# A change to a kernel

A Trainium2 kernel in raw Bass. Each change is traced through the code before it is run; then its result is given, and at the end why.

## The inputs

From the reference program:

~~~python
D_MODEL = 1024
BATCH = 1
SEQ = 256
DEPTH = 1
MEM_LEN = 256
EPS = 1e-6
D_FF = 2816
FFN_RES_WEIGHT = 0.5
CONV_A_WIDTH = D_MODEL
CONV_A_K = 3
SSM_D_INNER = 2 * D_MODEL
SSM_HEAD_DIM = 64
SSM_HEADS = SSM_D_INNER // SSM_HEAD_DIM
SSM_GROUPS = 4
SSM_STATE = 128
SSM_CONV_K = 4
SSM_CHUNK = 128
SSM_CONV_CH = SSM_D_INNER + 2 * SSM_GROUPS * SSM_STATE
XATTN_HEADS = 4
XATTN_HEAD_DIM = D_MODEL // XATTN_HEADS
XATTN_SCALE = 1.0 / math.sqrt(XATTN_HEAD_DIM)
IN_SIZES = (CONV_A_WIDTH, CONV_A_WIDTH, CONV_A_WIDTH,
            SSM_D_INNER, SSM_CONV_CH, SSM_HEADS,
            D_MODEL, D_MODEL)
D_IN_PROJ = sum(IN_SIZES)
IN_SPLITS = tuple(int(v) for v in np.cumsum(IN_SIZES)[:-1])
DEPTH_2 = 2
N_A_LAYERS = DEPTH_2 // 2
N_B_LAYERS = DEPTH_2 - N_A_LAYERS
GDN_HEADS = 6
GDN_DK = 128
GDN_DV = 128
GDN_QK_W = GDN_HEADS * GDN_DK
GDN_V_W = GDN_HEADS * GDN_DV
CONV_K = 4
CHUNK = 64
SWA_HEADS = 12
SWA_KV_HEADS = 2
SWA_DH = 64
SWA_GROUP = SWA_HEADS // SWA_KV_HEADS
def setup_inputs(seed=0):
    out = dict(first_inputs(seed))
    for name, value in second_inputs(seed + 1).items():
        if name != "x":
            out[name + "_2"] = value
    return out
def setup_inputs(seed=0):
    import zlib
    import numpy as np
    out = dict(_drawn_inputs(seed))
    spreads = {}
    factors = {'ffn1_norm': 3.738,
     'ssm_conv_b': 3.065,
     'ssm_d': 6.445,
     'ssm_norm': 4.315,
     'xattn_norm': 8.0,
     'mem_norm': 8.0,
     'ffn2_norm': 6.115,
     'ln_mix_2': 3.074,
     'ln_ffn_2': 2.882,
     'ln_mem_2': 8.0,
     'gdn_norm_2': 5.333,
     'swa_sinks_2': 43.401,
     'ln_kv_2': 8.0}
    for name, (base, spread) in spreads.items():
        noise = np.random.default_rng([zlib.crc32(name.encode()), seed]).standard_normal(out[name].shape)
        drawn = base * np.exp(spread * noise) if base else spread * noise
        out[name] = jnp.asarray(drawn.astype(out[name].dtype))
    for name, factor in factors.items():
        out[name] = (out[name] * factor).astype(out[name].dtype)
    return out
~~~

## The kernel

This version passes the check below. Parts that the changes do not touch are left out, as marked.

~~~python
from contextlib import ExitStack
import numpy as np
import concourse.bass as bass
from concourse import mybir
F32 = mybir.dt.float32
F32R = mybir.dt.float32r
I32 = mybir.dt.int32
ALU = mybir.AluOpType
ACT = mybir.ActivationFunctionType
AX = mybir.AxisListType
P = 128
S = 256
D = 1024
KT = D // P
# ... lines 15 to 18 left out
PLAN = [
# ... lines 20 to 26 left out
    ("q1", 3), ("mq1", 1), ("wo1", 4), ("ffn3_up", 22), ("ffn3_down", 11),
]
C0 = {}
NCHUNK = 0
for _name, _n in PLAN:
# ... lines 32 to 46 stand in the diff
PIECES, P0, G0, A0 = [], {}, {}, {}
# ... lines 48 to 61 stand in the diff
RAW, HI = 10, 6
NHG = 8
# ... lines 64 to 85 left out
U0 = {}
_u = 0
for _name, _n in SMALL:
    U0[_name] = _u
# ... lines 90 to 98 left out
for _name, _n in [(g, 8) for g in GAINS] + [
        ("conv_a", 24), ("ssm_conv", 96), ("ssm_conv_b", 24), ("ssm_d", 16), ("ssm_norm", 16),
        ("dt_bias", 1), ("a_log", 1), ("gdn_conv", 72), ("gdn_norm", 1), ("gdn_dt_bias", 1),
        ("gdn_a_log", 1), ("sinks", 12), ("inv_freq", 1), ("eps", 1)]:
# ... lines 103 to 105 left out
UPDATES = ["ffn0_down", "mix", "xo", "ffn1_down", "final", "wo0", "ffn2_down", "wo1", "ffn3_down"]
NORM = {
# ... lines 108 to 111 left out
STAT = {"ffn0": 0}
for _i, _name in enumerate(NORM):
    STAT[_name] = _i + 1
TURN = {n: i for i, n in enumerate([n for n in NORM if n != "final"])}
SPL = {n: i for i, n in enumerate(["ffn0", "mix", "xattn", "ffn1", "mix_a", "ffn2", "kv", "mix_b", "ffn3"])}
S0 = {}
# ... lines 118 to 124 stand in the diff
    ctx = ExitStack()
    with ctx:
        at = [(nc.sbuf_base + 31) // 32 * 32]
        names = [0]
        def place(name, shape, dt, kb):
            names[0] += 1
            return nc.alloc_sbuf_tensor_at(f"{name}_{names[0]}", shape, dt, offset=at[0] + int(kb * 1024))
        raw = place("raw", [P, RAW, 1024], F32, 0)
        w_lo = place("w_lo", [P, RAW, 1024], F32R, 0)
        w_hi = place("w_hi", [P, HI, 1024], F32R, 40)
# ... lines 135 to 140 stand in the diff
        WB = HB + 44
        CB = WB + 68
        ident = place("ident", [P, P], F32, CB)
        ones = place("ones", [P, P], F32, CB + 0.5)
        tri = place("tri", [P, 384], F32, CB + 1)
        par = place("par", [P, NPAR], F32, CB + 2.5)
        rs = place("rs", [P, S], F32, CB + 4.5)
        rs_mem = place("rs_mem", [P, S], F32, CB + 5.5)
# ... lines 149 to 156 left out
        gfin = place("gfin", [P, D], F32, WB + 20)
        gdiag = place("gdiag", [P, KT, P], F32, WB + 24)
        um_hi = place("um_hi", [P, KT, S], F32R, WB + 40)
        um_lo = place("um_lo", [P, KT, S], F32R, WB + 48)
        out_t = place("out_t", [P, KT, S], F32, WB + 24)
        sq_main = place("sq_main", [P, KT, S], F32, WB + 8)
# ... lines 163 to 169 stand in the diff
        y_a = place("y_a", [P, 2, D], F32, WB + 40)
        xbc = place("xbc", [P, 24, S], F32, WB)
# ... lines 172 to 191 left out
        gz = place("gz", [P, 2, 768], F32, WB + 24)
# ... lines 193 to 228 left out
        cs = place("cs", [P, 2, S], F32, WB + 54)
        pos = place("pos", [P, S], I32, WB + 42)
# ... lines 231 to 237 stand in the diff
        acs_dram = nc.dram_tensor("acs_scratch", [32, S], F32).ap()
        sems = {}
        def sem(name):
            if name not in sems:
                sems[name] = ctx.enter_context(nc.semaphore(name))
            return sems[name]
        raw_landed = [sem(f"raw_landed{i}") for i in range(RAW)]
        hi_made, split_done, piece_done, row_free = sem("hi_made"), sem("split_done"), sem("piece_done"), sem("row_free")
        unit_done, unit_free = sem("unit_done"), sem("unit_free")
        s0_done, acc_part, x_up, x_turned, x_in_done = sem("s0_done"), sem("acc_part"), sem("x_up"), sem("x_turned"), sem("x_in_done")
# ... lines 248 to 254 stand in the diff
                  "gl_root", "gl_rs", "picks", "pick_zero", "g_step", "gseg", "ex_done", "ex_free", "gexp", "gdecay", "lev_e", "lev_p", "lev_q", "lev_x", "lev_t", "o_eps", "go_ms", "mem_tree", "o_made", "o_used", "go_sq",
                  "go_sum", "go_root", "go_rs", "go_hi", "rope_tab", "rope_sin", "rope_t", "gain_diag", "out_made", "out_rest",
                  "out_done"):
            sem(s)
        W = sems
        def bank_of(u):
            return bank[5 + u % 3]
        def done(stage, n=None):
            return P0[stage] + 2 * (NUM[stage] if n is None else n)
        def x_at(name, s):
            change = NORM[name][0]
            k = UPDATES.index(change)
            return 4 * k + (4 if s else 3 if KIND.get(change) == "proj" else 2)
        def stat_of(name, what):
            o = 6 * (STAT[name] % 2) + 2 * ("sum", "root", "rstd").index(what)
            return stats[:, o:o + 2]
# ... lines 271 to 275 left out
        def proj_bank(name, s, p):
            if name == "wo1":
                return bank[(G0["mq1"] + s + p * (3 - 2 * s)) % 4]
            return bank[4 + 2 * s + p] if name == "mix" else bank[[FB[0], FB[2], FB[1], TB][2 * s + p]]
        def row_bank(r):
            if r >= G0["mq1"]:
                return bank[(G0["mq1"] + (r - G0["mq1"]) % 2) % 4] if r < G0["q1"] + 3 else bank[r % 4]
            return bank[r % 4]
# ... lines 284 to 289 stand in the diff
            b = bank[turn_banks(name)[2 * s + kt // 4]]
            return b[:].rearrange("p a (k c) -> p (a k) c", k=2)[:, kt % 4, :]
        ROW_STEPS = ["alog", "abs", "exp", "one", "ln", "den", "rec", "ratio", "log1p", "tiny", "sum", "dt", "la", "ones", "scan"]
# ... lines 293 to 313 left out
        def flat(b):
            return b[:].rearrange("p a c -> p (a c)")
        def quads(b, n=4):
            return b[:].rearrange("p a (k c) -> p (a k) c", k=2)[:, 0:n, :]
# ... lines 318 to 339 left out
        def _(pool):
# ... lines 341 to 351 left out
            def first_low():
# ... lines 353 to 395 left out
        def _(pe):
# ... lines 397 to 433 left out
            def half_pair(b, hi, lo, s, q, ready=None):
                h = PIECES[q][1]
                for k in range(4):
                    kt = 4 * h + k
                    if ready:
                        ready(s, kt)
                    c = slice(k * S, k * S + S)
                    a = slice(s * P, s * P + P)
                    mm(b[:], hi[:, kt, a], w_hi[:, q % HI:q % HI + 2, c], start=kt == 0, stop=False)
                    mm(b[:], hi[:, kt, a], w_lo[:, q % RAW:q % RAW + 2, c], start=False, stop=False)
                    m = mm(b[:], lo[:, kt, a], w_hi[:, q % HI:q % HI + 2, c], start=False, stop=kt == KT - 1)
                return m
# ... lines 446 to 460 left out
            def acc_stage(name, ready, first=None, halfway=None, at=None, lead=0, between=None, tail=2):
# ... lines 462 to 519 left out
            def first_pair(name, hi, lo, kts, ready):
                for kt in kts:
# ... lines 522 to 533 left out
                    if kt in (3, 5):
                        m.then_inc(piece_done, 2)
            def turn(name, s, src=x):
                i = TURN[name]
                if src is x:
                    pe.wait_ge(x_up, x_at(name, s))
                for k4 in range(2):
                    if src is not x:
                        pe.wait_ge(n_xn, 4 * XN[name] + 2 * s + k4 + 1)
                    for kt in range(4 * k4, 4 * k4 + 4):
                        m = nc.tensor.transpose(turned(name, s, kt), src[:, s, kt * P:kt * P + P], ident[:])
                    m.then_inc(n_t, 1)
            def split_ready(name):
                return lambda s, kt: pe.wait_ge(n_lo, 16 * SPL[name] + 8 * s + kt + 1)
            def both_ready(name):
                return lambda kt: pe.wait_ge(n_lo, 16 * SPL[name] + 8 + kt + 1)
            def mem_sum(k, sq, b):
                if k:
                    pe.wait_ge(m_sd, k)
                pe.wait_ge(W["mem_tree"], 3 * k + 3)
                mm(b[:, 0, :], ones[:], sq[:, 0, :], start=True, stop=True).then_inc(m_sum, 1)
            def start_unit(u):
# ... lines 556 to 596 stand in the diff
                    b = bank[i % 4]
                    if i >= 4:
# ... lines 599 to 758 left out
            acc_stage("ssm_out", lambda q: pe.wait_ge(W["y_lo"], 8 if q >= 12 else 6), None, lambda: merged_turn(0),
# ... lines 760 to 762 left out
            pe.wait_ge(m_sd, 1)
            for j in range(1, 4):
                row_stage("mem_k", mm_hi, mm_lo, sub=(j, 1))
            proj_stage("mix", u_hi, u_lo, lambda s, kt: pe.wait_ge(W["m_lo"], 2 * s + kt // 4 + 1))
# ... lines 767 to 771 left out
            row_stage("xq", u_hi, u_lo, both_ready("xattn"))
            pe.wait_ge(row_free, G0["xq"] + 4)
            run(attention("xatt", lambda i: [q_t[:, 2 * i + d, :] for d in range(2)], lambda i: [k_t[:, 2 * i + d, :] for d in range(2)],
                      lambda i, mc, t: v_n[:, mc, i * S + t * P:i * S + t * P + P], pr_x, pt_x))
# ... lines 776 to 792 stand in the diff
            turn("mix_a", 1, xn)
            pair_stage("mem2v", um_hi, um_lo, sub=[(0, 1)])
            row_stage("ba", u_hi, u_lo, both_ready("mix_a"), tiles=1)
# ... lines 796 to 829 left out
            def gate(j, h):
                g = G0["gz"] + j
                if h == 0:
                    pe.wait_ge(row_free, g - 3)
                nat_piece("gz", j, h, bank[g % 4 if j < 2 else NB], u_hi, u_lo)
# ... lines 835 to 1107 left out
        def _(act):
# ... lines 1109 to 1123 left out
            def after(q):
                feed(q + 1 + HI)
            def square(name, s):
# ... lines 1127 to 1130 left out
                if s:
                    act.wait_ge(n_sq, 2 * STAT[name] + 1)
                fn(junk[name][:], x[:, s, :], ACT.Square, accum_out=stat_of(name, "sum")[:, s:s + 1]).then_inc(n_sq, 1)
            def root(name, s=None):
                a = slice(0, 2) if s is None else slice(s, s + 1)
                act.wait_ge(n_sq, 2 * STAT[name] + (2 if s is None else s + 1))
                fn(stat_of(name, "root")[:, a], stat_of(name, "sum")[:, a], ACT.Sqrt, bias=col("eps"), scale=1.0 / D).then_inc(n_sd, 2 if s is None else 1)
            def normalised(name, s):
                act.wait_ge(n_rs, 2 * STAT[name] + s + 1)
                for k4 in range(2):
                    a = slice(512 * k4, 512 * k4 + 512)
                    fn(xn[:, s, a], x[:, s, a], ACT.Identity, scale=stat_of(name, "rstd")[:, s:s + 1]).then_inc(n_xn, 1)
            def hi_part(name, s, gain, dst=u_hi, turn=None):
                for kt in range(KT):
                    if kt % 4 == 0 and turn:
                        act.wait_ge(n_lo, 16 * SPL[turn] + 8 * s + kt + 4)
                    elif kt % 4 == 0:
                        act.wait_ge(n_t, 4 * TURN[name] + 2 * s + kt // 4 + 1)
                    fn(dst[:, kt, s * P:s * P + P], turned(turn or name, s, kt), ACT.Identity, scale=col(gain, kt)).then_inc(n_hi, 1)
            def mem_squares(k, sq):
                act.wait_ge(W["loaded_mem2" if k else "loaded_mem"], 16)
                for q in range(4):
                    fn(sq[:, 2 * q:2 * q + 2, :], mem_t[:, 2 * q:2 * q + 2, :], ACT.Square).then_inc(m_sq, 1)
# ... lines 1154 to 1197 stand in the diff
                    after(d + 16)
                    fn(warm[:, f:f + 1], col("eps"), ACT.Sqrt)
            def attention(stage, scale, probs):
# ... lines 1201 to 1302 left out
            def beside(j):
                r, steps = rows, ROW_STEPS
                if j == 1:
                    chain(act, W["row_step"], steps, "exp", lambda: fn(r[2][0:32, :], r[1][0:32, :], ACT.Exp, scale=-1.0))
                if j == 2:
                    chain(act, W["row_step"], steps, "ln", lambda: fn(r[3][0:32, :], r[1][0:32, :], ACT.Ln))
                if j == 7:
                    act.wait_ge(W["row_step"], len(ROW_STEPS))
                    act.dma_start(acs_dram, rows[7][0:32, :]).then_inc(W["scratch"], 16)
                if j == 9:
                    act.wait_ge(W["scratch"], 16)
                    bc_load(0)
                    bc_load(1)
# ... lines 1316 to 1400 left out
            def merged_hi(s):
                for d in range(2):
                    i = 2 * s + d
                    act.wait_ge(W["mg_t"], i + 1)
                    fn(four(u_hi, d, s), quads(bank[4 + i]), ACT.Copy).then_inc(W["m_hi"], 1)
# ... lines 1406 to 1425 left out
            after(P0["xo"] + 5)
            act.wait_ge(unit_done, U0["gfin"])
            load(mem_t[:], mem2_in, "loaded_mem2")
            def ffn1_early():
# ... lines 1430 to 1444 stand in the diff
            after(P0["mem2k"] - 1)
# ... lines 1446 to 1459 left out
            def l2(j):
# ... lines 1461 to 1468 left out
                if 0 <= n < 6:
                    if n >= 4:
                        act.wait_ge(W["gl_sum"], n - 3)
                    act.wait_ge(W["conv_act"], 12 + n + 1)
# ... lines 1473 to 1480 left out
            def gate(j):
                act.wait_ge(piece_done, done("gz", j + 1))
                fn(gz[:, :, S * j:S * j + S], bank[(G0["gz"] + j) % 4 if j < 2 else NB][:], ACT.Silu).then_inc(row_free, 1)
# ... lines 1484 to 1551 left out
                root("ffn2")
            act.wait_ge(unit_free, U0["att2"])
# ... lines 1554 to 1560 stand in the diff
                fn(cs[:, 0, :], ang[2][:], ACT.Sin).then_inc(W["rope_sin"], 1)
            ffn(2, ffn2_early, sines)
# ... lines 1563 to 1582 left out
            def out_hi(o):
                u = att2_unit("O", o)
                act.wait_ge(unit_done, u + 1)
                fn(h_hi[:, out_tile("att2", o), :], bank_of(u)[:, 0, :], ACT.Copy).then_inc(W["at_hi"], 1)
# ... lines 1587 to 1615 left out
            def out_part(s, kts):
                for kt in kts:
                    if kt % 4 == 0:
                        act.wait_ge(n_t, 4 * TURN["out"] + 2 * s + kt // 4 + 1)
                    fn(out_t[:, kt, s * P:s * P + P], turned("out", s, kt), ACT.Identity, scale=col("ln_final_2", kt)).then_inc(W["out_made"], 1)
# ... lines 1621 to 1629 left out
        def _(dve):
# ... lines 1631 to 1633 left out
            def rstd(name, s=None):
                a = slice(0, 2) if s is None else slice(s, s + 1)
                dve.wait_ge(n_sd, 2 * STAT[name] + (2 if s is None else s + 1))
                v.reciprocal(stat_of(name, "rstd")[:, a], stat_of(name, "root")[:, a]).then_inc(n_rs, 2 if s is None else 1)
            def lo_part(name, s, gain, hi=u_hi, lo=u_lo, turn=None):
                turn = turn or name
                a = slice(s * P, s * P + P)
                for kt in range(KT):
                    if kt % 4 == 0:
# ... lines 1643 to 1650 stand in the diff
                    else:
                        dve.wait_ge(acc_part, A0[name] + d + 1)
                elif s and d:
                    dve.wait_ge(piece_done, done(name))
# ... lines 1655 to 1684 stand in the diff
                    v.tensor_copy(dst(j), bank[(G0[stage] + j) % 4][:]).then_inc(row_free, 1)
            def taps(stage, wname, dst, k, n, tap0, then=lambda j: None):
                cnt = tap0
                for j in range(n):
                    dve.wait_ge(W["conv_first"], (0 if stage == "xbc" else 12) + j + 1)
                    b = bank[(G0[stage] + j) % 4]
                    for d in range(1, k):
                        if d > 1:
                            dve.wait_ge(W["conv_tap"], cnt)
                        for t in range(2):
# ... lines 1695 to 1699 left out
                            else:
                                m.then_inc(W["conv_tap"], 1)
# ... lines 1702 to 1746 left out
            def mem_tree(k, sq, step):
                n = 4 >> step
                if step:
                    dve.wait_ge(W["mem_tree"], 3 * k + step)
                else:
                    dve.wait_ge(m_sq, 4 * k + 4)
                v.tensor_tensor(sq[:, 0:n, :], sq[:, 0:n, :], sq[:, n:2 * n, :], ALU.add).then_inc(W["mem_tree"], 1)
# ... lines 1754 to 1758 left out
            def attention(stage, scale, probs, pt):
# ... lines 1760 to 1778 left out
                def evacuate(n):
# ... lines 1780 to 1785 left out
                    else:
# ... lines 1787 to 1792 left out
                        v.tensor_tensor(lo, o, hi.bitcast(F32), ALU.subtract).then_inc(unit_free, 1)
# ... lines 1794 to 1808 left out
            v.memset(still[:], 0.0).then_inc(W["still_set"], 1)
            dve.wait_ge(W["loaded_par"], 16)
            v.tensor_scalar(small[:, 48:60], par[:, PC["sinks"]:PC["sinks"] + 12], 8.0, None, ALU.mult).then_inc(W["sink_up"], 1)
            for kt in range(KT):
                dve.wait_ge(n_hi, 2 * kt + 2)
                v.scalar_tensor_tensor(out=u_lo[:, kt, :], in0=xf[:, kt, :], scalar=col("ffn1_norm", kt), in1=u_hi[:, kt, :].bitcast(F32),
                                       op0=ALU.mult, op1=ALU.subtract).then_inc(n_lo, 2)
            dve.wait_ge(W["loaded_const"], 48)
            for s in range(2):
                for d in range(2):
# ... lines 1819 to 1831 stand in the diff
            for j in range(4):
                g = G0["short_cv"] + 2 * j
                dve.wait_ge(piece_done, P0["short_cv"] + 4 * j + 4)
                dve.wait_ge(W["short_act"], j + 1)
# ... lines 1836 to 1839 left out
                m.then_inc(W["short_cv"], 1)
                for d in (1, 2):
                    dve.wait_ge(W["short_cv"], 3 * j + d)
# ... lines 1843 to 1845 left out
                    m.then_inc(W["short_cv"], 1)
            dve.wait_ge(W["short_cv"], 12)
            for j in range(4):
                a = slice(2 * j, 2 * j + 2)
                dve.wait_ge(piece_done, done("short_b", j + 1))
                v.tensor_tensor(cc[:, a, :], cc[:, a, :], bank[(G0["short_b"] + j) % 4][:], ALU.mult).then_inc(row_free, 1)
                dve.wait_ge(W["short_hi"], j + 1)
                v.tensor_tensor(h_lo[:, a, :], cc[:, a, :], h_hi[:, a, :].bitcast(F32), ALU.subtract).then_inc(W["short_lo"], 1)
            for p in range(2):
                for s in range(2):
                    if s:
                        dve.wait_ge(piece_done, P0["short_out"] + 4 * p + 4)
# ... lines 1858 to 1866 left out
            def beside(j):
                if j < 5:
                    for _ in range(SHARE[j]):
                        next(widths)
                if j == 6:
                    u = U0["cols"]
                    dve.wait_ge(unit_done, u + 1)
                    v.tensor_copy(cols[:].rearrange("p a h -> p (a h)"), bank_of(u)[:, 0, 0:P]).then_inc(unit_free, 1)
                    dve.wait_ge(unit_free, u + 1)
                if 7 <= j < 11:
                    i = j - 7
                    for c in range(2):
                        u = U0["xn"] + 2 * i + c
                        dve.wait_ge(unit_done, u + 1)
                        v.tensor_tensor(x_dt[:, i, c, :].rearrange("p (h c) -> p h c", c=64),
                                        flat(bank_of(u)).rearrange("p (h c) -> p h c", c=64),
                                        cols[:, c, 8 * i:8 * i + 8].unsqueeze(2).to_broadcast([P, 8, 64]), ALU.mult).then_inc(unit_free, 1)
# ... lines 1884 to 1988 left out
            def values(p):
                for s in range(2):
                    if s:
                        dve.wait_ge(piece_done, P0["mem_v"] + 4 * p + 4)
                    else:
                        dve.wait_ge(s0_done, S0["mem_v"] + p + 1)
                    v.tensor_copy(v_n[:, s, 512 * p:512 * p + 512], flat(bank[(G0["mem_v"] + 2 * p + s) % 4])).then_inc(row_free, 1)
# ... lines 1996 to 2006 left out
            lo_part("ffn1", 1, "ffn2_norm")
            rstd("ffn1")
            for kt in range(KT):
                m = v.tensor_scalar(gdiag[:, kt, :], ident[:], col("final_norm", kt), None, ALU.mult)
# ... lines 2011 to 2019 stand in the diff
            dve.wait_ge(x_up, 4 * UPDATES.index("final"))
            for i in range(4):
                s, a = i // 2, slice(512 * (i % 2), 512 * (i % 2) + 512)
                v.scalar_tensor_tensor(out=x[:, s, a], in0=x[:, s, a], scalar=stat_of("final", "rstd")[:, s:s + 1], in1=gfin[:, a],
# ... lines 2024 to 2028 left out
            for s in range(2):
                if s:
                    dve.wait_ge(piece_done, done("mem2v"))
                else:
                    dve.wait_ge(s0_done, S0["mem2v"] + 1)
# ... lines 2034 to 2039 left out
            dve.wait_ge(piece_done, done("ba"))
# ... lines 2041 to 2058 left out
            def beside(j):
                if j < 5:
                    for _ in range(SHARE[j]):
                        next(gates)
                if j == 5:
                    chain(dve, W["g_step"], GDN_STEPS, "bone", lambda: v.tensor_scalar(grow[5][32:38, :], grow[6][32:38, :], 1.0, None, ALU.add))
                    chain(dve, W["g_step"], GDN_STEPS, "brec", lambda: v.reciprocal(grow[6][32:38, :], grow[5][32:38, :]))
                if j == 7:
                    dve.wait_ge(W["gl_root"], 1)
                    v.reciprocal(lrow[32:38, :], lrow[32:38, :]).then_inc(W["gl_rs"], 1)
                    dve.wait_ge(W["gl_rs"], 1)
                    v.tensor_tensor(brow[32:38, :], lrow[32:38, :], grow[6][32:38, :], ALU.mult).then_inc(W["gl_rs"], 1)
# ... lines 2071 to 2267 left out
            def beside_zeros():
# ... lines 2269 to 2278 left out
                v.tensor_copy(band_r[:], band[:]).then_inc(W["band_up"], 1)
                v.tensor_copy(ident_r[:], ident[:]).then_inc(W["band_up"], 1)
# ... lines 2281 to 2287 stand in the diff
            lo_part("kv", 0, "ln_kv_2", h_hi, h_lo)
            add("ffn2_down", 1, 0)
            add("ffn2_down", 1, 1)
            rstd("kv", 1)
# ... lines 2292 to 2294 left out
            dve.wait_ge(piece_done, done("kv_v"))
# ... lines 2296 to 2300 left out
            def rope(n):
                dve.wait_ge(piece_done, done("kv_k") if n == 0 else done("q1", n))
# ... lines 2303 to 2305 left out
                v.tensor_tensor(rtmp[0][:], b[:], cs[:, 0:1, :].to_broadcast([P, 2, S]), ALU.mult).then_inc(W["rope_cs"], 1)
                v.tensor_tensor(rtmp[1][:], b[:], cs[:, 1:2, :].to_broadcast([P, 2, S]), ALU.mult).then_inc(W["rope_cs"], 1)
# ... lines 2308 to 2410 left out
    return np.eye(P, dtype=np.float32), np.full((P, P), 1.0 / P, np.float32), tri, lvl, rot, inv, band
# ... lines 2412 to 2425 left out
def kernel(**inputs):
# ... lines 2427 to 2429 left out
    ident, ones, tri, lvl, rot, inv, band = _constants()
# ... lines 2431 to 2441 left out
    def ffn(up, down):
        return [_pairs(up[:, :F], up[:, F:]), _accs(down)]
# ... lines 2444 to 2484 left out
~~~

## The check

Each version is built for the chip and then run in the instruction-level simulator with its race detector on. The run must end, and the outputs must be finite and agree with the reference within bounds. A version can fail by a data race, a semaphore race, a deadlock, NaN or inf, wrong values, a read of memory that it has not written, or a refusal by the build. The simulator fills memory that was never written with NaN and refuses most reads of bytes that still belong to an earlier tile.

## Change 1, to the kernel above

~~~diff
--- before.py
+++ after.py
@@ -32,15 +32,15 @@
     C0[_name] = NCHUNK
     NCHUNK += _n
 ORDER = [
-    ("ffn0_up", 22, "pair"), ("ffn0_down", 11, "acc"),
+    ("ffn0_up", 22, "up"), ("ffn0_down", 11, "acc"),
     ("gate_a", 4, "pair"), ("short_cv", 8, "row"), ("short_b", 4, "row"), ("short_out", 4, "pair"),
     ("dt", 1, "row"), ("xbc", 12, "row"), ("z", 8, "pair"), ("gate_b", 4, "pair"),
     ("ssm_out", 8, "acc"), ("mem_k", 4, "row"), ("mix", 4, "proj"), ("mem_v", 4, "pair"),
-    ("xq", 4, "row"), ("xo", 4, "proj"), ("ffn1_up", 22, "pair"), ("ffn1_down", 11, "acc"),
+    ("xq", 4, "row"), ("xo", 4, "proj"), ("ffn1_up", 22, "up"), ("ffn1_down", 11, "acc"),
     ("mem2k", 2, "row"), ("mem2v", 2, "pair"), ("ba", 1, "row"), ("qkv", 9, "row"),
-    ("mq0", 1, "row"), ("gz", 3, "nat"), ("wo0", 4, "proj"), ("ffn2_up", 22, "pair"), ("ffn2_down", 11, "acc"),
+    ("mq0", 1, "row"), ("gz", 3, "nat"), ("wo0", 4, "proj"), ("ffn2_up", 22, "up"), ("ffn2_down", 11, "acc"),
     ("kv_v", 1, "nat"), ("kv_k", 1, "row"), ("mq1", 1, "row"), ("q1", 3, "row"), ("wo1", 4, "proj"),
-    ("ffn3_up", 22, "pair"), ("ffn3_down", 11, "acc"),
+    ("ffn3_up", 22, "up"), ("ffn3_down", 11, "acc"),
 ]
 NUM = {name: n for name, n, _ in ORDER}
 KIND = {name: kind for name, _, kind in ORDER}
@@ -48,14 +48,14 @@
 _g = _a = 0
 for _name, _n, _kind in ORDER:
     P0[_name], G0[_name], A0[_name] = len(PIECES), _g, _a
-    if _kind in ("pair", "proj"):
+    if _kind in ("pair", "proj", "up"):
         for _j in range(0, _n, 2):
             for _h in range(2):
                 PIECES += [(C0[_name] + _j, _h), (C0[_name] + _j + 1, _h)]
     else:
         for _j in range(_n):
             PIECES += [(C0[_name] + _j, 0), (C0[_name] + _j, 1)]
-    _g += 0 if _kind in ("acc", "proj") else _n
+    _g += {"acc": 0, "proj": 0, "up": 2}.get(_kind, _n)
     _a += {"acc": 3, "proj": 2}.get(_kind, 0)
 NPIECE = len(PIECES)
 assert NPIECE == 2 * NCHUNK
@@ -118,7 +118,7 @@
 _s = 0
 for _name, _n, _kind in ORDER:
     S0[_name] = _s
-    _s += _n // 2 if _kind == "pair" else 0
+    _s += {"pair": _n // 2, "up": 1}.get(_kind, 0)
 XN = {n: i for i, n in enumerate(["mix", "xattn", "mix_a", "kv", "out"])}
 def build(nc, x_in, mem_in, mem2_in, pos_in, w_in, par_in, ident_in, ones_in, tri_in, lvl_in, rope_in,
           band_in, out):
@@ -135,6 +135,7 @@
         x = place("x", [P, 2, D], F32, 64)
         u_hi = place("u_hi", [P, KT, S], F32R, 72)
         u_lo = place("u_lo", [P, KT, S], F32R, 80)
+        u_both = place("u_both", [P, 2, KT, S], F32R, 72)
         HB = 88
         h_hi = place("h_hi", [P, FT, S], F32R, HB)
         h_lo = place("h_lo", [P, FT, S], F32R, HB + 22)
@@ -163,7 +164,8 @@
         sq_mem = place("sq_mem", [P, KT, S], F32, WB + 16)
         mem_t = place("mem_t", [P, KT, S], F32, WB + 56)
         act_g = [place("act_g", [P, 2, S], F32, WB + 2 * i) for i in range(2)]
-        hid = [place("hid", [P, 2, S], F32, WB + 4 + 2 * i) for i in range(2)]
+        hid = place("hid", [P, 2, S], F32, WB + 4)
+        rs_diag = place("rs_diag", [P, 2, P], F32, WB + 6)
         cv = place("cv", [P, KT, S], F32, WB)
         cc = place("cc", [P, KT, S], F32, WB + 8)
         ctmp = [place("ctmp", [P, 2, S], F32, WB + 16 + 2 * i) for i in range(2)]
@@ -231,7 +233,8 @@
         ang = [place("ang", [P, S], F32, WB + 48 + i) for i in range(4)]
         band_r = place("band_r", [P, 2, S], F32R, WB + 38)
         ident_r = place("ident_r", [P, P], F32R, WB + 40)
-        bank = [ctx.enter_context(nc.psum_tensor(f"bank{i}", [P, 2, S], F32)) for i in range(8)]
+        banks = ctx.enter_context(nc.psum_tensor("banks", [P, 16, S], F32))
+        bank = [banks[:, 2 * i:2 * i + 2, :] for i in range(8)]
         NB = 4
         FB = [2, 1, 0]
         TB = 3
@@ -248,7 +251,7 @@
         n_sq, n_sd, n_rs, n_xn, n_t, n_hi, n_lo = [sem(f"norm_{s}") for s in ("sq", "sd", "rs", "xn", "t", "hi", "lo")]
         m_sq, m_sum, m_sd, m_rs, m_t, mem_hi, mem_lo = [sem(f"mem_{s}") for s in ("sq", "sum", "sd", "rs", "t", "hi", "lo")]
         for s in ("loaded_x0", "loaded_x1", "loaded_par", "loaded_const", "loaded_mem", "loaded_mem2", "loaded_lvl", "loaded_pos", "loaded_band",
-                  "still_set", "first_low", "ffn_act", "ffn_t", "ffn_hi", "ffn_lo", "short_act", "short_cv", "conv_tap", "conv_first", "conv_act", "short_hi",
+                  "still_set", "first_low", "ffn_low", "ffn_sum", "ffn_g", "rs_diag", "rs_sum", "rs_up", "ffn_act", "ffn_t", "ffn_hi", "ffn_lo", "short_act", "short_cv", "conv_tap", "conv_first", "conv_act", "short_hi",
                   "short_lo", "row_step", "scratch", "bc_landed0", "bc_landed1", "seg", "seg_exp", "decay", "skip_diag", "y_mm", "y_gated",
                   "g_sq", "g_ms", "g_rs", "z_tanh", "seg_raw", "half_set", "g_n", "y_t", "y_hi", "y_lo", "mg_part", "merged", "mg_t", "m_hi", "m_lo", "at_score",
                   "at_max", "at_row", "at_exp", "at_den", "at_p", "at_hi", "sink_up", "band_up", "at_rec", "rope_cs", "zeroed", "mem_heads", "s_step", "gl_sq", "gl_sum",
@@ -284,6 +287,9 @@
         score_banks = [bank[G0["kv_v"] % 4], bank[G0["kv_k"] % 4], bank[4]]
         def y_bank(g, c):
             return bank[4 + 2 * (g % 2) + c]
+        def sums(j, c):
+            t = banks[:, 8 * (j % 2) + 4 * c:8 * (j % 2) + 4 * c + 4, :].rearrange("p (t k) c -> p t k c", k=2)
+            return t[:, :, 0, :], t[:, :, 1, :]
         def att2_unit(what, i):
             return U0["att2"] + ATT2.index((what, i))
         def turned(name, s, kt):
@@ -556,41 +562,54 @@
                 if u >= 3:
                     pe.wait_ge(unit_free, u - 2)
                 return bank_of(u)
-            def hid_turn(f, j):
-                pe.wait_ge(row_free, G0[f"ffn{f}_up"] + 2 * j + 2)
-                if 11 * f + j:
-                    pe.wait_ge(W["ffn_lo"], 11 * f + j)
+            def hid_turn(f):
+                pe.wait_ge(row_free, G0[f"ffn{f}_up"] + 2)
                 for t in range(2):
                     for s in range(2):
-                        m = nc.tensor.transpose(bank[TB][:, t, s * P:s * P + P], hid[j % 2][:, s, t * P:t * P + P], ident[:])
+                        m = nc.tensor.transpose(bank[TB][:, t, s * P:s * P + P], hid[:, s, t * P:t * P + P], ident[:])
                 m.then_inc(W["ffn_t"], 1)
-            def ffn(f, between, ready, before_down=None, halfway=None, late=None):
+            def rs_spread(f):
+                pe.wait_ge(W["rs_diag"], 2 * f + 2)
+                for s in range(2):
+                    m = mm(bank[0][:, 0, s * P:s * P + P], ones[:], rs_diag[:, s, :], start=True, stop=True)
+                m.then_inc(W["rs_sum"], 1)
+            def ffn(f, between, ready, before_rows=None, halfway=None, at=None):
                 name = f"ffn{f}_up"
                 if G0[name]:
                     pe.wait_ge(row_free, G0[name])
-                for j in range(11):
-                    by_halves = f and j == 0
-                    for h, s in ((0, 0), (1, 0), (0, 1), (1, 1)) if by_halves else ((0, 0), (0, 1), (1, 0), (1, 1)):
-                        q, r = P0[name] + 4 * j + 2 * h, 2 * j + s
-                        if q and (by_halves or s == 0):
-                            pe.wait_ge(split_done, q + 2)
-                        if h == 0 and r >= 3:
-                            pe.wait_ge(row_free, G0[name] + r - 2)
-                        m = half_pair(bank[FB[r % 3]], u_hi, u_lo, s, q, ready if j == 0 else None)
-                        if s:
-                            m.then_inc(piece_done, 2)
-                        elif h:
-                            m.then_inc(s0_done, 1)
-                        if j == 0 and h == 0:
-                            between(s)
-                        elif h == 0 and s:
-                            hid_turn(f, j - 1)
-                            if late and j == 9:
-                                late()
-                if before_down:
-                    before_down()
-                acc_stage(f"ffn{f}_down", lambda q: pe.wait_ge(W["ffn_lo"], 11 * f + q // 2 + 1),
-                          lambda: hid_turn(f, 10), halfway, tail=2 if f == 1 else 5)
+                for h, s in ((0, 0), (1, 0), (0, 1), (1, 1)) if f else ((0, 0), (0, 1), (1, 0), (1, 1)):
+                    q = P0[name] + 2 * h
+                    if q and (f or s == 0):
+                        pe.wait_ge(split_done, q + 2)
+                    m = half_pair(bank[FB[s]], u_hi, u_lo, s, q, ready)
+                    if s:
+                        m.then_inc(piece_done, 2)
+                    elif h:
+                        m.then_inc(s0_done, 1)
+                    if h == 0:
+                        between(s)
+                if before_rows:
+                    before_rows()
+                for j in range(1, 11):
+                    if j == 2:
+                        pe.wait_ge(W["rs_up"], f + 1)
+                    if j >= 2:
+                        pe.wait_ge(W["ffn_lo"], 11 * f + max(j - 1, 1))
+                    for i in range(4):
+                        q, c, h = P0[name] + 4 * j + i, i % 2, i // 2
+                        pe.wait_ge(split_done, q + 1)
+                        for t in range(2):
+                            b = bank[4 * (j % 2) + 2 * c + t]
+                            for k in range(4):
+                                a, kt = slice(k * S + t * P, k * S + t * P + P), 4 * h + k
+                                mm(b[:], w_hi[:, q % HI, a], u_both[:, :, kt, :], start=kt == 0, stop=False, skip_group_check=True)
+                                m = mm(b[:, 1, :], w_lo[:, q % RAW, a], u_hi[:, kt, :], start=False, stop=kt == KT - 1, skip_group_check=True)
+                        m.then_inc(piece_done, 1)
+                        if (j, i) == (1, 0):
+                            hid_turn(f)
+                            rs_spread(f)
+                pe.wait_ge(W["ffn_lo"], 11 * f + 10)
+                acc_stage(f"ffn{f}_down", lambda q: pe.wait_ge(W["ffn_lo"], 11 * f + q // 2 + 1), None, halfway, at, tail=2 if f == 1 else 5)
             def attention(stage, q_of, k_of, v_of, probs, pt):
                 heads, per, h0 = HEADS[stage], PER[stage], HEAD0[stage]
                 def scores(i):
@@ -776,17 +795,15 @@
             proj_stage("xo", h_hi, h_lo, lambda s, kt: pe.wait_ge(unit_free, out_unit("xatt", kt // 2) + 1),
                        lambda: turn("ffn1", 0))
             def gain_and_mem2():
+                pe.wait_ge(W["ffn_lo"], 22)
+                pe.wait_ge(unit_free, U0["gfin"])
+                pe.wait_ge(W["gain_diag"], 1)
                 for n in range(2):
-                    b = start_unit(U0["gfin"] + n)
-                    pe.wait_ge(W["gain_diag"], 1)
                     for k in range(4):
-                        m = mm(quads(b)[:, k, :], ones[:], gdiag[:, 4 * n + k, :], start=k == 0, stop=k == 3, skip_group_check=True)
+                        m = mm(quads(bank[n])[:, k, :], ones[:], gdiag[:, 4 * n + k, :], start=k == 0, stop=k == 3, skip_group_check=True)
                     m.then_inc(unit_done, 1)
-                mem_sum(1, sq_main, bank[NB])
-            def banks_read():
-                pe.wait_ge(unit_free, U0["bacols"])
-                pe.wait_ge(m_sd, 2)
-            ffn(1, lambda s: turn("ffn1", 1) if s == 0 else None, split_ready("ffn1"), banks_read, late=gain_and_mem2)
+                mem_sum(1, sq_main, bank[2])
+            ffn(1, lambda s: turn("ffn1", 1) if s == 0 else None, split_ready("ffn1"), at=(7, gain_and_mem2))
             row_stage("mem2k", um_hi, um_lo, lambda kt: pe.wait_ge(mem_lo, 4 + kt // 2 + 1))
             turn("mix_a", 0, xn)
             pair_stage("mem2v", um_hi, um_lo, sub=[(0, 0)])
@@ -1154,44 +1171,50 @@
             def mem_root(k, r, b):
                 act.wait_ge(m_sum, k + 1)
                 fn(r[:], b[:, 0, :], ACT.Sqrt, bias=col("eps"), scale=P / D).then_inc(m_sd, 1)
-            def mem_hi_part(k, sq, dst):
+            def mem_hi_part(k, sq, dst, between=lambda q: None):
                 for q in range(4):
+                    between(q)
                     act.wait_ge(m_t, 4 * k + q + 1)
                     fn(dst[:, 2 * q:2 * q + 2, :], sq[:, 2 * q:2 * q + 2, :], ACT.Copy).then_inc(mem_hi, 1)
             def hid_hi(f, j):
                 act.wait_ge(W["ffn_t"], 11 * f + j + 1)
-                fn(h_hi[:, 2 * j:2 * j + 2, :], bank[TB][:], ACT.Copy).then_inc(W["ffn_hi"], 1)
+                fn(h_hi[:, 2 * j:2 * j + 2, :], sums(j, 1)[0] if j else bank[TB][:], ACT.Copy).then_inc(W["ffn_hi"], 1)
             def ffn(f, early, before_down=None, beside=None):
                 name, norm = f"ffn{f}_up", f"ffn{f}"
-                def gate(j, s):
-                    r = 2 * j + s
+                a, d = P0[name], P0[f"ffn{f}_down"]
+                after(a - 1)
+                early()
+                act.wait_ge(n_rs, 2 * STAT[norm] + 2)
+                after(a + 1)
+                for s in range(2):
                     if s:
-                        act.wait_ge(piece_done, done(name, 2 * j + 2))
+                        act.wait_ge(piece_done, done(name, 2))
                     else:
-                        act.wait_ge(s0_done, S0[name] + j + 1)
-                    if j >= 2:
-                        act.wait_ge(row_free, G0[name] + 2 * (j - 2) + s + 1)
-                    fn(act_g[j % 2][:, s, :], bank[FB[r % 3]][:, 0, :], ACT.Silu,
-                       scale=stat_of(norm, "rstd")[:, s:s + 1]).then_inc(W["ffn_act"], 1)
-                for j in range(11):
-                    a = P0[name] + 4 * j
-                    after(a - 1)
-                    if j == 0:
-                        early()
-                        act.wait_ge(n_rs, 2 * STAT[norm] + 2)
-                    after(a)
-                    if j:
-                        hid_hi(f, j - 1)
-                    after(a + 1)
-                    if beside:
-                        beside(j)
-                    gate(j, 0)
-                    gate(j, 1)
-                d = P0[f"ffn{f}_down"]
-                after(d - 1)
+                        act.wait_ge(s0_done, S0[name] + 1)
+                    fn(act_g[0][:, s, :], bank[FB[s]][:, 0, :], ACT.Silu, scale=stat_of(norm, "rstd")[:, s:s + 1]).then_inc(W["ffn_act"], 1)
+                after(a + 4)
+                act.wait_ge(W["rs_sum"], f + 1)
+                fn(rs[:], bank[0][:, 0, :], ACT.Copy, scale=float(P)).then_inc(W["rs_up"], 1)
+                hid_hi(f, 0)
+                after(a + 5)
+                for j in range(1, 11):
+                    act.wait_ge(piece_done, done(name, 2 * j + 2))
+                    fn(act_g[j % 2][:], sums(j, 0)[1], ACT.Copy).then_inc(W["ffn_low"], 1)
+                    fn(hid[:], sums(j, 1)[1], ACT.Copy).then_inc(W["ffn_low"], 1)
+                    after(a + 4 * j + 3)
+                    act.wait_ge(W["ffn_g"], 10 * f + j)
+                    fn(act_g[j % 2][:], act_g[j % 2][:], ACT.Silu).then_inc(W["ffn_act"], 1)
+                    if j < 10:
+                        after(a + 4 * j + 4)
+                    else:
+                        after(d)
+                    hid_hi(f, j)
+                    if j < 10:
+                        after(a + 4 * j + 5)
+                        if beside:
+                            beside(j + 1)
                 if before_down:
-                    before_down()
-                hid_hi(f, 10)
+                    before_down(d)
                 if f == 1:
                     after(d + 19)
                 else:
@@ -1430,15 +1453,17 @@
                 square("ffn1", 1)
                 hi_part("ffn1", 1, "ffn2_norm")
                 root("ffn1")
-            def mem2_sums(j):
+            def mem2_squares(j):
                 if j == 5:
                     mem_squares(1, sq_main)
-                if j == 10:
-                    for n in range(2):
-                        act.wait_ge(unit_done, U0["gfin"] + n + 1)
-                        fn(gfin[:, 512 * n:512 * n + 512], flat(bank_of(U0["gfin"] + n)), ACT.Copy, scale=float(P)).then_inc(unit_free, 1)
-                    mem_root(1, rs_mem, bank[NB])
-            ffn(1, ffn1_early, lambda: mem_hi_part(1, sq_main, um_hi), mem2_sums)
+            def gain_and_mem2(d):
+                after(d + 6)
+                for n in range(2):
+                    act.wait_ge(unit_done, U0["gfin"] + n + 1)
+                    fn(gfin[:, 512 * n:512 * n + 512], flat(bank[n]), ACT.Copy, scale=float(P)).then_inc(unit_free, 1)
+                mem_root(1, rs_mem, bank[2])
+                mem_hi_part(1, sq_main, um_hi, lambda q: after(d + 7 + 2 * q))
+            ffn(1, ffn1_early, gain_and_mem2, mem2_squares)
             square("final", 0)
             square("final", 1)
             root("final")
@@ -1554,7 +1579,7 @@
             load(pos[:], pos_in.to_broadcast([P, S]), "loaded_pos")
             load(rot[:], rope_in, "loaded_band")
             load(band[:], band_in, "loaded_band")
-            def sines():
+            def sines(d):
                 act.wait_ge(W["rope_tab"], 8)
                 fn(cs[:, 1, :], ang[3][:], ACT.Sin).then_inc(W["rope_sin"], 1)
                 act.wait_ge(W["rope_tab"], 12)
@@ -1643,8 +1668,8 @@
                         dve.wait_ge(n_hi, 16 * SPL[name] + 8 * s + kt + 4)
                     v.scalar_tensor_tensor(out=lo[:, kt, a], in0=turned(turn, s, kt), scalar=col(gain, kt), in1=hi[:, kt, a].bitcast(F32),
                                            op0=ALU.mult, op1=ALU.subtract).then_inc(n_lo, 1)
-            def add(change, s, d, scale=1.0):
-                name, k = change, UPDATES.index(change)
+            def add(change, s, d):
+                name, scale = change, 1.0
                 if KIND[name] == "proj":
                     if s:
                         dve.wait_ge(piece_done, P0[name] + 4 * d + 4)
@@ -1655,30 +1680,44 @@
                 else:
                     dve.wait_ge(acc_part, A0[name] + 2 * s + d + 1)
                 a = slice(512 * d, 512 * d + 512)
+                if name[0:3] == "ffn":
+                    scale = stat_of(name[0:4], "rstd")[:, s:s + 1]
                 b = proj_bank(name, s, d) if KIND[name] == "proj" else bank[4 + 2 * s + d]
                 v.scalar_tensor_tensor(out=x[:, s, a], in0=flat(b), scalar=scale, in1=x[:, s, a],
                                        op0=ALU.mult, op1=ALU.add).then_inc(x_up, 1)
             def hid_lo(f, j):
                 dve.wait_ge(W["ffn_hi"], 11 * f + j + 1)
                 a = slice(2 * j, 2 * j + 2)
-                v.tensor_tensor(h_lo[:, a, :], bank[TB][:], h_hi[:, a, :].bitcast(F32), ALU.subtract).then_inc(W["ffn_lo"], 1)
-            def ffn(f, before_down=None, beside=None):
+                v.tensor_tensor(h_lo[:, a, :], sums(j, 1)[0] if j else bank[TB][:], h_hi[:, a, :].bitcast(F32), ALU.subtract).then_inc(W["ffn_lo"], 1)
+            def ffn(f, scale=1.0, before_down=None, beside=None):
                 name, norm = f"ffn{f}_up", f"ffn{f}"
                 if G0[name]:
                     dve.wait_ge(row_free, G0[name])
-                for j in range(11):
-                    if j:
-                        hid_lo(f, j - 1)
+                dve.wait_ge(n_rs, 2 * STAT[norm] + 2)
+                for s in range(2):
+                    v.tensor_scalar(rs_diag[:, s, :], ident[:], stat_of(norm, "rstd")[:, s:s + 1], None, ALU.mult).then_inc(W["rs_diag"], 1)
+                for s in range(2):
+                    dve.wait_ge(W["ffn_act"], 12 * f + s + 1)
+                    v.scalar_tensor_tensor(out=hid[:, s, :], in0=bank[FB[s]][:, 1, :], scalar=scale, in1=act_g[0][:, s, :],
+                                           op0=ALU.mult, op1=ALU.mult).then_inc(row_free, 1)
+                hid_lo(f, 0)
+                for j in range(1, 11):
+                    g, u, n = sums(j, 0)[0], sums(j, 1)[0], 20 * f + 2 * j
+                    dve.wait_ge(W["ffn_low"], n - 1)
+                    v.tensor_tensor(g, g, act_g[j % 2][:], ALU.add).then_inc(W["ffn_sum"], 1)
+                    dve.wait_ge(W["ffn_low"], n)
+                    v.tensor_tensor(u, u, hid[:], ALU.add).then_inc(W["ffn_sum"], 1)
+                    dve.wait_ge(W["ffn_sum"], n - 1)
+                    dve.wait_ge(W["rs_up"], f + 1)
+                    v.tensor_tensor(act_g[j % 2][:], g, rs[:].unsqueeze(1).to_broadcast([P, 2, S]), ALU.mult).then_inc(W["ffn_g"], 1)
+                    dve.wait_ge(W["ffn_sum"], n)
+                    dve.wait_ge(W["ffn_act"], 12 * f + 2 + j)
+                    v.scalar_tensor_tensor(out=u, in0=u, scalar=scale, in1=act_g[j % 2][:], op0=ALU.mult, op1=ALU.mult).then_inc(W["ffn_t"], 1)
+                    hid_lo(f, j)
                     if beside:
                         beside(j)
-                    for s in range(2):
-                        dve.wait_ge(W["ffn_act"], 22 * f + 2 * j + s + 1)
-                        v.scalar_tensor_tensor(out=hid[j % 2][:, s, :], in0=bank[FB[(2 * j + s) % 3]][:, 1, :],
-                                               scalar=stat_of(norm, "rstd")[:, s:s + 1], in1=act_g[j % 2][:, s, :],
-                                               op0=ALU.mult, op1=ALU.mult).then_inc(row_free, 1)
                 if before_down:
                     before_down()
-                hid_lo(f, 10)
             def copy_rows(stage, dst, j0=0, n=None):
                 for j in range(j0, n if n is not None else NUM[stage]):
                     dve.wait_ge(piece_done, done(stage, j + 1))
@@ -1819,13 +1858,13 @@
                     dve.wait_ge(x_turned, 2 * s + d + 1)
                     v.tensor_copy(x[:, s, 512 * d:512 * d + 512], flat(bank[4 + 2 * s + d])).then_inc(x_in_done, 1)
             rstd("ffn0")
-            ffn(0)
-            add("ffn0_down", 0, 0, 0.5)
-            add("ffn0_down", 0, 1, 0.5)
+            ffn(0, 0.5)
+            add("ffn0_down", 0, 0)
+            add("ffn0_down", 0, 1)
             rstd("mix", 0)
             lo_part("mix", 0, "mix_norm")
-            add("ffn0_down", 1, 0, 0.5)
-            add("ffn0_down", 1, 1, 0.5)
+            add("ffn0_down", 1, 0)
+            add("ffn0_down", 1, 1)
             rstd("mix", 1)
             lo_part("mix", 1, "mix_norm")
             dve.wait_ge(row_free, G0["short_cv"])
@@ -2011,9 +2050,9 @@
             m.then_inc(W["gain_diag"], 1)
             def mem2_norm():
                 mem_norm(1, "ln_mem_2", sq_main, rs_mem, um_hi, um_lo)
-            ffn(1, mem2_norm, lambda j: mem_tree(1, sq_main, j - 6) if 6 <= j < 9 else None)
+            ffn(1, 0.5, mem2_norm, lambda j: mem_tree(1, sq_main, j - 6) if 6 <= j < 9 else None)
             for i in range(4):
-                add("ffn1_down", i // 2, i % 2, 0.5)
+                add("ffn1_down", i // 2, i % 2)
             rstd("final")
             dve.wait_ge(n_rs, 2 * STAT["final"] + 2)
             dve.wait_ge(unit_free, U0["bacols"])
@@ -2281,7 +2320,7 @@
                 dve.wait_ge(piece_done, P0["ffn2_down"] + 16)
                 for t in (kz, vz):
                     v.memset(t[:], 0.0).then_inc(W["zeroed"], 1)
-            ffn(2, beside_zeros)
+            ffn(2, 1.0, beside_zeros)
             add("ffn2_down", 0, 0)
             add("ffn2_down", 0, 1)
             rstd("kv", 0)
~~~

### Trace

1. Hunks in order.
- ORDER, P0/G0 and S0: the ffn up stages get kind "up", with 2 rows, 1 s0 count and 44 pieces each.
- Tiles: u_both lies over u_hi and u_lo; hid becomes one tile; rs_diag is at WB+6. PSUM becomes one tensor `banks`, and bank[i] is a slice of it.
- Semaphores: ffn_low, ffn_sum, ffn_g, rs_diag, rs_sum, rs_up. `sums(j, c)` gives the high and low halves of two banks.
- PE ffn: j=0 as before; j=1..10 with weights stationary in banks 4*(j%2)..+3; hid_turn and rs_spread run once.
- ffn1: the gfin sums and the mem2 sum move to banks 0, 1, 2, at piece 7 of ffn1_down.
- ACT ffn: low halves copied, Silu in SBUF, before_down(d).
- DVE: rstd moves from hid into `add`; the 0.5 moves into hid; before_down follows hid_lo(10).

2. Does the smaller G0 shift later banks? Each up stage loses 20 rows, and 20 % 4 = 0. G0["mem2k"] becomes 2+4+8+4+4+1+12+8+4+4+4+4+2 = 61, so mem2k keeps banks 1 and 2. Row_free rises by two per ffn (`.then_inc(row_free, 1)` for s=0,1) and s0_done by one. piece_done: j=0 gives 2+2 and j=1..10 give 4 each, 44 in all. `done(name, 2*j+2)` is P0+4j+4, which matches.

3. Is the new matmul the same product? PIECES order per j is gate half 0, up half 0, gate half 1, up half 1, so c = i % 2 and h = i // 2 are right. `a = slice(k*S + t*P, ...)` selects 128 stationary columns of the 256 per k. u_both is 2*8*256*4 = 16384 bytes at 72 KiB, exactly u_hi then u_lo. The moving operand is 2x256 = 512 columns, within one 2 KiB bank. The kt=0 matmul covers the whole bank with start, so `b[:, 1, :]` with start=False adds to set bits, under the Trainium skill's PSUM page on has_written. The low half therefore holds hi·lo + lo·hi. The high half never gets stop=True; the gdiag loop of the passing code leaves its k=0 region likewise, under the same skip_group_check.

4. sums: rows 8*(j%2)+4c+2t+k agree with bank 4*(j%2)+2c+t. Output is hidden rows by 256 tokens, which is the layout hid_turn gives for j=0.

5. Scaling. Column tokens need rstd along the free axis: rs_spread multiplies ones (1/P) by the diagonal, and ACT copies with `scale=float(P)`. Both halves are single matmuls, so the second start harms no data. Silu(g·rs) is right; u lacks rstd, and `add` applies stat_of(name[0:4], "rstd") per token row, as j=0 also omits it. Is that stat still alive at the add? STAT parity alternates, so mix, final and kv write the other slot; the slot is reused only two norms later, after these adds.

6. Bank reuse on PE. j=2 writes banks 0..3: FB[0]=2 and FB[1]=1 are released by hid_turn's `row_free ... + 2`, bank 0 by rs_up, bank 3 by ffn_lo ≥ 11f+1. j=3 waits 11f+2, that is hid_lo(1), the last reader of banks 6, 7; DVE read 4, 5 earlier in its own order. j=10 waits 11f+9, hid_lo(8). ffn_down, in banks 4..7, waits 11f+10, hid_lo(9).

7. First use of banks 4..7 at j=1. For f=1, 2, 3 the turned banks are released through `ready` on n_lo, which j=0 waits in full where split_ready is used; xatt units are released before xo. For f=0 the x transposes sit in 4..7 and DVE copies them out; the wait must come from the `before_rows` argument in the ffn0 call, which is left out. The parameter kept its position and ffn_down needed that same release, so no printed line shows a gap.

8. Collisions within one j. ACT reads gate lows (banks 4, 5) before ffn_low n-1, then up lows (6, 7). DVE touches 4, 5 after n-1 and 6, 7 after n. With n = 20f+2j the counts fit two increments per j; ffn_sum likewise; ffn_g is 10 per ffn; ffn_act 2+10 = 12. hid_hi reads u after ffn_t, and hid_lo after ffn_hi. Each DVE op within one j has one PSUM input, and those that write PSUM write fp32, legal by the skill's PSUM access rules.

9. Can ffn_t, incremented by PE and DVE, be met by the wrong one? DVE's j=1 increment follows hid_lo(f,0), which waits ffn_hi, which follows ACT's wait for 11f+1. The order is closed.

10. SBUF reuse. hid at j=1 is overwritten after hid_hi(f,0) saw the transposes finish; at j=2 after ffn_t of j=1, which follows the DVE read. act_g[j%2] is rewritten two trips later, after the same chain. rs_diag's bytes were hid[1]; its write waits n_rs, which follows the x updates and thus the previous stage's consumers. Other readers of rs are left out.

11. Deadlock through feed. `after(q)` needs piece_done q+1 and supplies through q+6. after(a+1) supplies a+7, covering j=1. after(a+4) needs only (1,0), whose increment precedes hid_turn and rs_spread. Middle, j=5: on entry a+27 is fed; after(a+24) needs piece (6,0), which waits hid_lo(4), done because hid_hi(4) was issued earlier. Last: after(d) needs the first down piece, which needs hid_lo(9), also done. The inside of acc_stage is left out.

12. The moved gfin work. `pe.wait_ge(W["ffn_lo"], 22)` is hid_lo(1,10), the last reader of banks 0..3. ACT did hid_hi(10) before before_down, so it is reached. mem_sum needs mem_tree 6, from DVE j=6..8, whose squares ACT issued at beside(5). ACT's after(d+6) needs seven pieces, all before the hook. mem_hi_part waits for down pieces that need ffn_lo, split_done and the hook's waits, none of which comes from mem_norm, so DVE in mem_norm is served.

13. Who protects banks 1 and 2 from mem2k? Its `mem_lo` ≥ 5 follows mem_hi and m_sd, both behind ACT's gfin reads on a strict FIFO queue. banks_read is no longer needed, because ffn1_down's banks hold neither sum. `unit_free U0["bacols"]` still counts both gfin copies.

14. sines(d) and beside_zeros both move behind part 10, so ffn_lo no longer waits on them. The left-out ffn3 calls must fit the new signatures; no printed line contradicts that.

15. No fault is found in the printed lines. The riskiest new access is the j=2 write to banks 0..3, closed by the ffn_lo, row_free and rs_up waits, with banks 4..7 of ffn0 resting on an unseen argument. The forecast is a pass.

Verdict before the run: it passes the check (chance of passing: 79 in 100).

### Result

The version read memory that it had not written, or went out of bounds.

~~~text
RuntimeError: Attempt to read data for sbuf tensor u_both_7_55 (id: 12) accessed memory that's potentially conflicting with
  - u_hi_5_53 (line 131, 
~~~

## Trying a fix

The message refuses a read of `u_both_7_55`, because its bytes conflict with `u_hi_5_53`, the tile placed at line 131. The change adds `place("u_both", [P, 2, KT, S], F32R, 72)` over `u_hi` at 72 KiB and `u_lo` at 80 KiB. The printed writers, such as `hi_part` and `lo_part`, write through `u_hi` and `u_lo`, and none writes `u_both`. The first matmul of j=1 reads `u_both[:, :, kt, :]`, whose bytes still belong to the two older tiles. Equal addresses, as step 3 computes, do not give one owner. The repair must give writers and readers one tensor. Making `u_hi` and `u_lo` slices of `u_both` does so for every use, and keeps the 512-column operand. The change already treats PSUM so, with `bank` sliced from `banks`; no second read-only alias is printed.

~~~diff
--- before.py
+++ after.py
@@ -134,7 +134,7 @@
         w_hi = place("w_hi", [P, HI, 1024], F32R, 40)
         x = place("x", [P, 2, D], F32, 64)
-        u_hi = place("u_hi", [P, KT, S], F32R, 72)
-        u_lo = place("u_lo", [P, KT, S], F32R, 80)
         u_both = place("u_both", [P, 2, KT, S], F32R, 72)
+        u_hi = u_both[:, 0, :, :]
+        u_lo = u_both[:, 1, :, :]
         HB = 88
         h_hi = place("h_hi", [P, FT, S], F32R, HB)
~~~

All writes through `u_hi` and `u_lo` now claim bytes of `u_both`, so the joint read finds its own tensor. Each slice keeps shape [P, KT, S] and its old address, and no count or space total moves. The slices are access patterns rather than tiles, which only a left-out use could mind. The larger risk is a fault behind this one, since the j=1 to 10 path, the moved gain sums and the early `rs_diag` write had not yet run. Chance of passing: 72 in 100.

The patched version passed the check.

The patched version passed, so the run confirms that one tensor over both halves satisfies the check; it was not run on a chip. The patch puts ownership right in the allocation and leaves addresses and instructions as they were, so the check falls quiet on the same program. It gives up no overlap and no part of the change. "no second read-only alias is printed" holds for the tiles the change adds; who writes `w_lo` over `raw` is left out.

## Why change 1 failed

The deciding rule is the check's own: most reads of bytes that still belong to an earlier tile are refused, this one among them. Before the change, `half_pair` read `hi[:, kt, a]` and `lo[:, kt, a]` in separate matmuls, each under the name that had written the bytes, so no read crossed names. That the refused read is the moving operand of the new matmul is likely, as it is the only printed read of `u_both`.

On a chip (not run) only the checker objects. The Trainium skill's SBUF page describes an operand as a start address with step and count pairs. Both names give the same addresses, already written before j=0 reads them.

The trace in hindsight. Step 3 went wrong: "u_both is 2*8*256*4 = 16384 bytes at 72 KiB, exactly u_hi then u_lo." The address arithmetic is right and was taken as proof that the operand was legal. Who writes those bytes under the name `u_both` was not asked. Step 15 then said that no fault is found in the printed lines, which was false, and called the j=2 bank writes the riskiest new access.

The printed text held the answer: three `place` calls make three tensors, and the check's wording covers bytes of an earlier tile. Sharing an offset is allowed in the passing kernel: `raw` and `w_lo` both sit at 0. So the overlap itself was not the fault; reading under a name that had not written was.

Step 7 also says that ffn0's wait "must come from" `before_rows`. That was a guess about an unseen argument. The patched version leaves that call as it is and passes, so it brought no failure there.

To carry over. When a change places a new tensor over live bytes and reads them through it, check that the bytes are written under that tensor or views of it. Equal addresses do not satisfy this simulator.
